# A change to a kernel

A Trainium2 kernel in raw Bass. Each change is traced through the code before it is run; then its result is given, and at the end why.

## The inputs

From the reference program:

~~~python
D_MODEL = 1024
BATCH = 1
SEQ = 256
DEPTH = 1
DEC_BATCH = 8
DEC_SEQ = 4
PAST_LEN = 2048
PAGE_SIZE = 128
D_MIX = D_MODEL
SSD_WIDTH = D_MIX // 2
SSD_HEAD_DIM = 64
SSD_HEADS = SSD_WIDTH // SSD_HEAD_DIM
SSD_GROUPS = 2
HEADS_PER_GROUP = SSD_HEADS // SSD_GROUPS
D_STATE = 128
CONV_W = 4
CONV_DIM = SSD_WIDTH + 2 * SSD_GROUPS * D_STATE
SSD_CHUNK = 128
MLP_WIDTH = D_MIX - SSD_WIDTH
MLP_HEADS = 8
MLP_HEAD_DIM = MLP_WIDTH // MLP_HEADS
MLP_CHUNK = 128
IN_DIM = SSD_WIDTH + CONV_DIM + SSD_HEADS + 2 * MLP_WIDTH
N_EXPERTS = 32
TOP_K = 4
D_FF = D_MODEL
SWIGLU_LIMIT = 7.0
SWIGLU_ALPHA = 1.702
MOE_BLOCK = 128
PLE_DIM = 256
EPS = 1e-6
kernel_name = "hymba_ssd_chunkmlp_moe_step"
~~~

The reference program's inputs, by name, type and shape:

~~~text
x_prompt: float32 [1, 256, 1024]
x_sample: float32 [8, 4, 1024]
state_ssm: float32 [1, 8, 8, 64, 128]
state_conv: float32 [1, 8, 3, 1024]
p_prompt: float32 [1, 1, 256, 256]
p_sample: float32 [1, 8, 4, 256]
norm_mix_g: float32 [1, 1024]
w_in: float32 [1, 1024, 2568]
conv_w: float32 [1, 4, 1024]
conv_b: float32 [1, 1024]
dt_bias: float32 [1, 8]
a_log: float32 [1, 8]
d_skip: float32 [1, 8]
ssd_norm_g: float32 [1, 512]
v_norm_g: float32 [1, 512]
v_norm_b: float32 [1, 512]
w_spatial: float32 [1, 8, 128, 128]
b_spatial: float32 [1, 8, 128]
mlp_out_g: float32 [1, 512]
w_out: float32 [1, 1024, 1024]
norm_moe_g: float32 [1, 1024]
w_router: float32 [1, 1024, 32]
b_router: float32 [1, 32]
w_up: float32 [1, 32, 1024, 2048]
b_up: float32 [1, 32, 2048]
w_down: float32 [1, 32, 1024, 1024]
b_down: float32 [1, 32, 1024]
norm_ple_g: float32 [1, 1024]
w_ple_gate: float32 [1, 1024, 1024]
w_ple_proj: float32 [1, 256, 1024]
norm_final_g: float32 [1024]
~~~

## The kernel

This version passes the check below. Parts that the changes do not touch are left out, as marked.

~~~python
from contextlib import ExitStack
import concourse.bass as bass
from concourse import mybir
ALU = mybir.AluOpType
ACT = mybir.ActivationFunctionType
AX_X = mybir.AxisListType.X
F32 = mybir.dt.float32
BF16 = mybir.dt.bfloat16
I32 = mybir.dt.int32
P = 128
D = 1024
KD = D // P
T_PROMPT, B_S, L_S = 256, 8, 4
T_S = B_S * L_S
T = T_PROMPT + T_S
ROWS = [128, 128, T_S]
TOK = [slice(0, 128), slice(128, 256), slice(256, T)]
NCH = 3
# ... lines 19 to 27 left out
LIMIT, ALPHA, EPS = 7.0, 1.702, 1e-6
NEG = -1e30
BIG = 3e38
def plan_psum():
    both = [(c, hf) for c in range(NCH) for hf in range(2)]
    jobs = [("gx", 1, None)]
    jobs += [(("xT", *ch), 1, None) for ch in both]
    jobs += [(("xbc", t), 2, b) for t, b in enumerate((7, 0, 1, 2))]
    jobs += [("rsb", 1, 3), ("dtT", 1, 4), ("par", 3, 5), ("dt", 3, 6), (("wT", 0), 1, 7), (("wT", 1), 1, 3), ("bT", 1, 0)]
    jobs += [("acum", 2, 4), ("acT", 1, 5), (("xbc", 4), 2, 6), ("acb2", 1, 2), ("decs", 1, 7)]
    jobs += [(("acb", q // GROUPS, q % GROUPS), 2, b) for q, b in enumerate((1, 3, 5, 0))]
    jobs += [(("xbc", t), 2, b) for t, b in ((5, 4), (6, 2), (7, 6))] + [("rep", 2, 1), (("z", 0), 1, 3)]
    jobs += [(("cv", 0), 1, 5), (("cv", 1), 1, 7)]
    jobs += [(("cb", c), 2, b) for c, b in enumerate((0, 4, 2))]
    jobs += [(("xtm", 0), 1, 6), (("btm", 0), 1, 1), (("xtm", 1), 1, 3), (("btm", 1), 1, 5), (("xtm", 2), 1, 7), (("btm", 2), 4, 0)]
    jobs += [("yos", 4, 6), (("z", 1), 1, 1)]
    jobs += [(("h0T", b), 1, (2, 3, 4, 5)) for b in range(B_S)]
    jobs += [(("st", c), 1, (7, 0)) for c in range(2)]
    jobs += [(("yd", 0), 1, 2), (("yd", 1), 1, 3), ("yo1", 1, 4), (("yd", 2), 1, 5)]
    jobs += [("zuv2", 3, 7)] + [(("ns", 0, t), 4, (2, 3, 4, 5)) for t in range(4)] + [(("v", 0), 1, 6)]
    jobs += [(("ns", 1, t), 4, (0, 1, 2, 3)) for t in range(4)] + [(("v", 1), 1, 7), ("hf", 1, 4)]
    jobs += [(("u", 0), 1, 5), (("u", 1), 1, 6)]
    few = (7, 6, 5)
    jobs += [(("cat", c, 0), 1, (2, 3, 4)) for c in ORDER] + [(("sp", n), 1, few) for n in (2, "a", "b")]
    jobs += [(("wo", 2), 4, 0)] + [(("wo", c, hf), 1, 1 + 2 * c + hf) for c in range(2) for hf in range(2)]
    jobs += [(("cat", c, 1), 1, few) for c in ORDER]
    jobs += [(("mT", 2, 0), 1, 5), (("mT", 2, 1), 1, 6), (("lgT", 2), 1, 7), (("lg", 2), 1, 0)]
    jobs += [(("mT", 0, 0), 1, 1), (("mT", 0, 1), 1, 2), (("lgT", 0), 1, 7), (("lg", 0), 1, 0), (("mT", 1, 0), 1, 5)]
# ... lines 56 to 62 stand in the diff
            place[name] = (list(full), list(free))
            continue
        if not isinstance(bank, int):
            banks = bank or tuple(range(8))
            turn[banks] = turn.get(banks, -1) + 1
            bank = banks[turn[banks] % len(banks)]
        place[name] = (bank, full[bank] + 1, free[bank], free[bank] + reads)
        full[bank] += 1
        free[bank] += reads
    return place
def build(nc, I, O):
    PS = plan_psum()
    ctx = ExitStack()
    with ctx:
# ... lines 77 to 81 left out
        h = sb("h", [P, NCH, D])
        aT = sb("aT", [P, KD, T])
# ... lines 84 to 113 left out
        ss_x, rs_x, ss_m, rs_m, ss_o, rs_o, ss_p, rs_p, ss_f, rs_f, rs_v, ss_f2 = (stat[:, n, :] for n in range(12))
# ... lines 115 to 162 left out
        rem = view(4608, NCH, D)
# ... lines 164 to 167 left out
        aT_flat = aT[:, :, :].rearrange("p k t -> p (k t)")
# ... lines 169 to 178 left out
        pp = view(17916, NCH, D)
        w_pp, prows, pT = view(17916, 2, D), view(19964, NCH, PLE), view(16844, 2, T)
# ... lines 181 to 185 left out
        pgs = view(10240, NCH, D)
        hn = view(4608, NCH, D)
        gfin = view(7680, D)
        yout = view(13312, NCH, D)
# ... lines 190 to 194 left out
        w_pg = ring[:, 0:8192].rearrange("p (k n) -> p k n", k=KD)
# ... lines 196 to 206 left out
        bank = [ctx.enter_context(nc.psum_tensor(f"bank{b}", [P, 512], F32)) for b in range(8)]
        bup_split = nc.dram_tensor("bup_split", [3, NE, 2 * FF + D], BF16, kind="Internal").ap()
        bank_full = [ctx.enter_context(nc.semaphore(f"bank_full{b}")) for b in range(8)]
        bank_free = [ctx.enter_context(nc.semaphore(f"bank_free{b}")) for b in range(8)]
        S = semaphores(
            "a_ok ach act_ready bias_in oh_ok oh_tab aex_ok anexp a0_free a0_full a1_free a1_full bmask_ok brow_in bs_in bup_in "
            "bup_parts bup_stored cmask_ok consts conv_ok cv_out dec_in dt_in sel8_ok dtabs dtadd dtexp dtln "
            "eac_ok fin_ss fss g_ok g_ready gex gf_in gl_ok g_in rdiag_ok rs_ok zuv_ok tap_ok nac_ok rsg_ok rsv_ok vz_ok pbr_in h0_in h0t_used hf_out hfin hss ident_ok idle_ok "
# ... lines 215 to 217 left out
            "gm_in pre_ok root_ok xact_ok xdtd_ok xt_full xt_ready y_full y_ok y_out ygs yn_ok yo_ok ysb_ok z_in")
# ... lines 219 to 233 left out
            b, _, _, after = PS[name]
            eng.wait_ge(bank_free[b], after)
        def scatter_reads(j):
            return sum(2 if SCATTER[m][0] == 2 else 1 for m in range(j % 2, j + 1, 2))
        def freed(name):
            return bank_free[PS[name][0]]
        PP, PP_BANK = [(2, None), (0, 0), (0, 1), (1, 0), (1, 1)], [3, 5, 6, 7, 0]
        PAIRS = BODY * MID // 2
# ... lines 242 to 248 stand in the diff
        hs3 = lambda ap: ap.rearrange("p (h d) -> p h d", d=HD)
        def over(ap, shape):
            return ap.unsqueeze(2).to_broadcast(shape)
        block = ctx.enter_context(nc.Block())
        @block.sync
        def _(sp):
            xr = I["x_prompt"].rearrange("a (c p) d -> p (a c) d", p=P)
# ... lines 256 to 371 left out
            for x in range(BODY):
                fetch(n_more * NE + BODY * last + x, BODY * last + x, x)
            sp.wait_ge(S["up_full"], n_pass * (2 * NE))
            wpg = I["w_ple_gate"][0].rearrange("(k p) n -> p k n", p=P)
            for q in range(2):
                sp.dma_start(w_pg[:, 4 * q:4 * q + 4, :], wpg[:, 4 * q:4 * q + 4, :]).then_inc(pw_in[q], 16)
            sp.wait_ge(S["h_ok"], 6)
            sp.dma_start(gfin, I["norm_final_g"].partition_broadcast(P)).then_inc(S["gf_in"], 16)
# ... lines 380 to 386 stand in the diff
                    else:
                        sp.dma_start(O["y_sample"].rearrange("b s d -> (b s) d")[:, half], yout[0:T_S, 2, half])\
                          .then_inc(S["y_out"], 16)
            sp.wait_ge(S["y_out"], 32 * NCH)
        @block.gpsimd
        def _(pool):
            n_done = [0]
            def step(ins):
                n_done[0] += 1
                ins.then_inc(S["pch"], 1)
                pool.wait_ge(S["pch"], n_done[0])
# ... lines 398 to 458 left out
            pool.dma_start(O["new_conv_prompt"][0, 0], cv[T_S - 3:T_S, :]).then_inc(S["cv_out"], 16)
            for t in range(1, L_S):
                at = 2 * T_S - B_S + B_S * t
                pool.dma_start(O["new_conv_sample"][0, :, t - 1, :], cv[at:at + B_S, :]).then_inc(S["cv_out"], 16)
# ... lines 463 to 465 left out
            pool.dma_start(O["new_ssm_sample"][0].rearrange("b h q n -> b (h q) n").rearrange("b (t p) n -> p b t n", p=P),
                           h0).then_inc(S["ns_out"], 16)
            stored(pool, "hf")
            pool.dma_start(O["new_ssm_prompt"][0, 0].rearrange("h q n -> (h q) n").rearrange("(t p) n -> p t n", p=P),
                           xdt[:, 0, :].rearrange("p (t n) -> p t n", t=4)).then_inc(S["hf_out"], 16)
            pool.wait_ge(S["vn_ok"], 3)
            pool.dma_start(O["new_chunk_v_sample"][0].rearrange("b s d -> (b s) d"), vs[0:T_S, 2, :])\
# ... lines 473 to 493 left out
            def row_rstd(n):
                c = ORDER[n]
                out, sums = rs_o[:, c:c + 1], ss_o[:, c:c + 1]
                v, t = nwt[:, 0, 0:1], nwt[:, 1, 0:1]
                pool.wait_ge(S["hss"], n + 1)
                step(pool.tensor_scalar(v, sums, 1.0 / D, EPS, ALU.mult, ALU.add))
# ... lines 500 to 519 left out
        def _(pe):
            def open_bank(name):
                b, _, before, _ = PS[name]
                if before:
                    pe.wait_ge(bank_free[b], before)
                return bank[b]
            def close_bank(name, mm):
                mm.then_inc(bank_full[PS[name][0]], 1)
# ... lines 528 to 534 left out
            o = open_bank("gx")
            for k in range(KD):
                mm = pe.transpose(o[:, k:k + 1], prow[0:1, k * P:(k + 1) * P], ident[0:1, 0:1])
            close_bank("gx", mm)
            def transposed(name, src, c, k0=0):
                o = open_bank(name)
# ... lines 541 to 544 left out
                close_bank(name, mm)
            def rows_product(tag, c, w, ks=range(KD), first=True, last=True, src=aT, halves=(0, 1), split=False):
                for hf in ((None,) if c == 2 else halves):
                    name = (tag, 2) if c == 2 else (tag, c, hf)
                    o = open_bank(name) if first else bank[PS[name][0]]
                    sums = 2 if split and c == 2 else 1
                    for k in ks:
                        start, stop = first and k - ks[0] < sums, last and ks[-1] - k < sums
                        for f in ((0, 1) if c == 2 else (hf,)):
                            at = T_S * (2 * (k % sums) + f)
                            out = o[at:at + T_S, :] if c == 2 else o[:, :]
                            mm = pe.matmul(out, src[:, k, TOK[c]], w[:, k, 512 * f:512 * f + 512], start=start, stop=stop)
                    if last:
                        close_bank(name, mm)
# ... lines 559 to 565 left out
            def cleared(name):
                o = open_bank(name)
                pe.matmul(o[:, :], idle_rows[:, 0:P], idle_rows[:, 0:512], start=True, stop=True)
                return o
            def project_xbc(ts, ks=range(KD)):
                for t in ts:
                    o = open_bank(("xbc", t)) if ks[0] == 0 else bank[PS[("xbc", t)][0]]
                    for k in ks:
                        pe.wait_ge(xbc_in[k // 2], 16)
                        mm = pe.matmul(o[:, 0:T], w_xbc[:, k, t * P:(t + 1) * P], aT[:, k, :],
                                       start=(k == 0), stop=(k == KD - 1))
                    if ks[-1] == KD - 1:
                        close_bank(("xbc", t), mm)
# ... lines 579 to 585 left out
            o = open_bank("rsb")
            for c in range(NCH):
                mm = pe.matmul(o[:, TOK[c]], ones[0:ROWS[c], :], rdiag[0:ROWS[c], c, 0:ROWS[c]], start=True, stop=True)
            close_bank("rsb", mm)
            pe.wait_ge(S["dt_in"], 16)
            o = cleared("dtT")
            for k in range(KD):
                at = T_S * (k % 4)
                mm = pe.matmul(o[at:at + HEADS, 0:T], w_dt[:, k, :], aT[:, k, :], start=(k < 4), stop=(k >= 4))
            close_bank("dtT", mm)
            pe.wait_ge(S["par_in"], 16 * 7)
            o = open_bank("par")
# ... lines 598 to 601 left out
            close_bank("par", mm)
# ... lines 603 to 605 left out
            o = open_bank("dt")
            for c in range(NCH):
                mm = pe.matmul(o[0:ROWS[c], 8 * c:8 * c + 8], dtT[:, TOK[c]], sel8, start=True, stop=True)
            close_bank("dt", mm)
            project_xbc((1, 2), range(4, 8))
            pe.wait_ge(S["wmask"], 1)
            for q in range(2):
                o = open_bank(("wT", q))
                for j in range(4):
                    mm = pe.transpose(o[:, j * P:(j + 1) * P], wsp[:, 4 * q + j, :], ident[:, :])
                close_bank(("wT", q), mm)
            pe.wait_ge(S["bs_in"], 16)
            o = open_bank("bT")
            close_bank("bT", pe.transpose(o[:, 0:MHEADS], bsn[0:MHEADS, :], ident[0:MHEADS, 0:MHEADS]))
# ... lines 620 to 622 left out
            o = open_bank("acum")
# ... lines 624 to 627 left out
            close_bank("acum", mm)
# ... lines 629 to 633 left out
            close_bank("acT", mm)
            project_xbc((4,))
            pe.wait_ge(S["a_ok"], 1)
            o = open_bank("acb2")
# ... lines 638 to 640 left out
            close_bank("acb2", mm)
            pe.wait_ge(S["aex_ok"], 1)
            o = open_bank("decs")
            for t in range(4):
                mm = pe.matmul(o[:, 8 * t:8 * t + 8], aex[0:T_S, t * P:(t + 1) * P], seq_s[:, :], start=True, stop=True)
            close_bank("decs", mm)
            stored(pe, "acT")
            outs = [open_bank(("acb", q // GROUPS, q % GROUPS)) for q in range(4)]
            for q in range(4):
                r = slice(T_S * q, T_S * q + T_S)
                mm = pe.matmul(outs[q][:, :], ones[r, :], bd[r, :], start=True, stop=True)
                close_bank(("acb", q // GROUPS, q % GROUPS), mm)
# ... lines 653 to 655 left out
            o = open_bank("rep")
            pe.matmul(o[0:T_S, 0:32], rep4[:, :], wspT[0:L_S, :, 0:L_S], start=True, stop=True)
            mm = pe.matmul(o[0:T_S, 32:40], rep4[:, :], bsp[0:L_S, :], start=True, stop=True)
            close_bank("rep", mm)
            def project_step(tag, n, c, k):
                if k == 0:
                    pe.wait_ge(S[tag + "_in"], 16)
                    open_bank((tag, c))
                mm = pe.matmul(bank[PS[(tag, c)][0]][:, :], aT[:, k, TOK[c]], w_zuv[n][:, k, :],
# ... lines 665 to 758 left out
            close_bank("zuv2", mm)
# ... lines 760 to 765 left out
            o = open_bank("hf")
            for t in range(4):
                mm = pe.transpose(o[:, t * P:(t + 1) * P], hs2[:, t * P:(t + 1) * P], ident[:, :])
            close_bank("hf", mm)
# ... lines 770 to 776 left out
            o = open_bank(("sp", 2))
# ... lines 778 to 780 left out
            close_bank(("sp", 2), mm)
            pe.wait_ge(S["vn_ok"], 3)
            for q in range(2):
                o = open_bank(("sp", "ab"[q]))
# ... lines 785 to 788 left out
                close_bank(("sp", "ab"[q]), mm)
# ... lines 790 to 806 left out
            def turned_logits(c, ks=range(KD)):
                o = open_bank(("lgT", c)) if ks[0] == 0 else bank[PS[("lgT", c)][0]]
                for k in ks:
# ... lines 810 to 812 left out
                    mm = pe.matmul(o[at:at + NE, 0:ROWS[c]], wrt[:, k, :], aT[:, k, TOK[c]], start=(k < 4), stop=(k >= 4))
                if ks[-1] == KD - 1:
                    close_bank(("lgT", c), mm)
            def logits(c):
                stored(pe, ("lgT", c))
                o = open_bank(("lg", c))
                close_bank(("lg", c), pe.matmul(o[0:ROWS[c], 0:NE], lgs[:, TOK[c]], sel32, start=True, stop=True))
# ... lines 820 to 846 left out
            o = open_bank("pos")
# ... lines 848 to 850 left out
            close_bank("pos", mm)
# ... lines 852 to 878 left out
            o = open_bank("pos1")
# ... lines 880 to 886 left out
            close_bank("pos1", mm)
# ... lines 888 to 915 left out
            def scatter(m, jobs):
                for j in jobs:
# ... lines 918 to 921 left out
                    for f in ((hf,) if c < 2 else (0, 1)):
                        mm = pe.matmul(o[:, :] if c < 2 else o[T_S * f:T_S * f + T_S, :], gselT[:, TOK[c]],
                                       ysb[:, 512 * f:512 * f + 512], start=True, stop=True)
                    mm.then_inc(s_full[j % 2], 1)
            def expert(q, x, add_before, first=False):
# ... lines 927 to 953 left out
                if odd:
                    pe.wait_ge(S["g_ok"], i + 1)
                    pe.wait_ge(S["a1_free"], 3 * m + 2)
                    for c in range(NCH):
                        mm = pe.transpose(bank[7][:, TOK[c]], gsel[0:ROWS[c], c, :], ident[0:ROWS[c], 0:ROWS[c]])
# ... lines 959 to 995 left out
            for k in range(2):
                for c in range(NCH):
                    mm = pe.transpose(bank[k][:, TOK[c]], prows[0:ROWS[c], c, k * P:(k + 1) * P], ident[0:ROWS[c], 0:ROWS[c]])
# ... lines 999 to 1004 left out
            for (c, hf), b in zip(PP, PP_BANK):
                for k in range(2):
                    for f in ((0, 1) if c == 2 else (hf,)):
                        out = bank[b][T_S * f:T_S * f + T_S, :] if c == 2 else bank[b][:, :]
                        mm = pe.matmul(out, pT[:, k, TOK[c]], w_pp[:, k, 512 * f:512 * f + 512],
# ... lines 1010 to 1022 left out
            for j, ((c, hf), b) in enumerate(zip(SCATTER, LAST_BANK)):
                for f in ((hf,) if c < 2 else (0, 1)):
                    mm = pe.matmul(bank[b][:, :] if c < 2 else bank[b][T_S * f:T_S * f + T_S, :], gselT[:, TOK[c]],
# ... lines 1026 to 1030 left out
                transposed(("nT", c, 1), h, c, 4)
            for c in ORDER:
                stored(pe, ("nT", c, 0))
                stored(pe, ("nT", c, 1))
                if c == 2:
                    pe.wait_ge(pw_in[0], 16)
                    rows_product("pg", 2, w_pg, range(4), last=False, split=True)
                    pe.wait_ge(pw_in[1], 16)
# ... lines 1039 to 1050 stand in the diff
            def step(ins):
                n_done[0] += 1
                ins.then_inc(S["ach"], 1)
                act.wait_ge(S["ach"], n_done[0])
            act.dma_start(prow[0:1, :], I["norm_mix_g"]).then_inc(S["g_in"], 16)
            act.dma_start(prow[1:25, :], I["state_conv"][0].rearrange("b k n -> (b k) n")).then_inc(S["par_in"], 16)
            act.dma_start(prow[25:29, :], I["conv_w"][0]).then_inc(S["par_in"], 16)
            act.dma_start(prow[29:30, :], I["conv_b"]).then_inc(S["par_in"], 16)
            act.dma_start(prow[30:31, 0:SSD], I["ssd_norm_g"]).then_inc(S["par_in"], 16)
            act.dma_start(prow[30:31, SSD:D], I["mlp_out_g"]).then_inc(S["par_in"], 16)
# ... lines 1061 to 1075 left out
            act.activation(rsb, o[:, 0:T], ACT.Copy).then_inc(freed("rsb"), 1)
            o = filled(act, "dtT")
            act.activation(dtT, o[:, 0:T], ACT.Copy).then_inc(freed("dtT"), 1)
            o = filled(act, "par")
            act.wait_ge(freed("par"), PS["par"][2] + 2)
            act.activation(xps[:, :, 0:3, :],
                           o[:, 0:33 * KD].rearrange("p (k n) -> p k n", k=KD)[:, :, 1:25]
                           .rearrange("p k (b j) -> p k j b", b=B_S), ACT.Copy).then_inc(freed("par"), 1)
# ... lines 1084 to 1087 left out
            def first_tap(t):
                stored(act, ("xbc", t))
                for out, src in zip(conv_out(t), (xp[:, t, 0:T_PROMPT], xps[:, t, 0:L_S, :])):
                    act.activation(out, src, ACT.Identity, bias=pf[:, t, 4:5], scale=pf[:, t, 0:1]).then_inc(S["tap_ok"], 1)
            first_tap(0)
            act.wait_ge(S["dtabs"], 1)
            act.activation(dtb, dta, ACT.Exp, scale=-1.0).then_inc(S["dtexp"], 1)
# ... lines 1095 to 1100 left out
            for q in range(2):
                o = filled(act, ("wT", q))
                act.activation(wspT[:, 4 * q:4 * q + 4, :].rearrange("p h i -> p (h i)"), o[:, :], ACT.Copy)\
# ... lines 1104 to 1112 left out
            def decays(c, g):
                stored(act, ("acb", c, g))
                for hh in range(HPG * g, HPG * g + HPG):
                    act.activation(lmat[c][:, hh, :], lmat[c][:, hh, :], ACT.Exp, bias=nacum[:, c, hh:hh + 1])\
# ... lines 1117 to 1124 left out
            for hh in range(HEADS):
                act.activation(lmat_s[:, hh, :], lmat_s[:, hh, :], ACT.Exp, bias=nacum_s[:, hh:hh + 1]).then_inc(S["lexp"], 1)
            first_tap(7)
            def conv_silu(ts):
                for t in ts:
# ... lines 1130 to 1134 left out
            act.activation(zs[:, 0, :], o[:, :], ACT.Silu, scale=rs_x[:, 0:1]).then_inc(freed(("z", 0)), 1)
            for hf in range(2):
                o = filled(act, ("cv", hf))
                act.activation(cv[0:CV_ROWS, 512 * hf:512 * hf + 512], o[0:CV_ROWS, :], ACT.Copy).then_inc(freed(("cv", hf)), 1)
            for c in range(NCH):
                r = slice(0, ROWS[c])
                o = filled(act, ("xtm", c))
                act.activation(xs[r, c, :], o[r, :], ACT.Copy).then_inc(freed(("xtm", c)), 1)
                o = filled(act, ("btm", c))
                if c < 2:
                    act.activation(btm[r, c, :, :].rearrange("p g n -> p (g n)"), o[r, 0:256], ACT.Copy)\
                       .then_inc(freed(("btm", c)), 1)
                else:
                    for t in range(4):
                        g = t // 2
                        act.activation(b4[T_S * t:T_S * t + T_S, :], o[r, N_ST * g:N_ST * g + N_ST], ACT.Copy)\
                           .then_inc(freed(("btm", c)), 1)
            def gelu(name, c, dst):
                o = filled(act, (name, c))
                act.activation(dst[:, c, :], o[:, :], ACT.Gelu_apprx_tanh, scale=rs_x[:, c:c + 1]).then_inc(freed((name, c)), 1)
            for b in range(B_S):
# ... lines 1156 to 1158 left out
                act.activation(h0t[:, b % 4, :], o[:, :], ACT.Copy).then_inc(freed(("h0T", b)), 1)
            o = filled(act, ("z", 1))
            act.activation(zs[:, 1, :], o[:, :], ACT.Silu, scale=rs_x[:, 1:2]).then_inc(freed(("z", 1)), 1)
# ... lines 1162 to 1177 left out
            for c in ORDER:
                r = slice(0, ROWS[c])
                for g in range(GROUPS):
                    part = xs[r, c, 256 * g:256 * g + 256]
                    act.activation(part, part, ACT.Copy, scale=rs_g[r, 2 * c + g:2 * c + g + 1]).then_inc(S["yn_ok"], 1)
            gelu("v", 1, vs)
            o = filled(act, "hf")
            act.activation(xdt[:, 0, :], o[:, :], ACT.Copy).then_inc(freed("hf"), 1)
            act.wait_ge(S["rsv_ok"], 1)
            for c in ORDER:
                r = slice(0, ROWS[c])
                act.activation(vs[r, c, :], vs[r, c, :], ACT.Identity, bias=nmr[r, c:c + 1], scale=rs_v[r, c:c + 1])\
# ... lines 1190 to 1193 left out
            for n, c in enumerate(ORDER):
                r = slice(0, ROWS[c])
                act.wait_ge(S["mix_ok"], n + 1)
                squares(junk[r, :], us[r, c, :], ss_m[r, c:c + 1], "mss", n)
            def row_squares(n):
# ... lines 1199 to 1202 left out
                squares(rem[r, c, :], h[r, c, :], ss_o[r, c:c + 1], "hss", n)
            def half_squares(hf):
                stored(act, ("wo", 1, hf))
                half = slice(512 * hf, 512 * hf + 512)
                squares(rem[:, 1, half], h[:, 1, half], (ss_o, ss_f2)[hf][:, 1:2], "hss", 2 + hf)
            def part(n, k):
                c = ORDER[n]
                r = slice(0, ROWS[c])
                if k == 0:
                    act.wait_ge(S["rso_ok"], n + 1)
                    act.activation(mbs[r, :] if c == 2 else mbf[:, c, 0, :], h[r, c, :], ACT.Copy,
                                   scale=rs_o[r, c:c + 1]).then_inc(S["m1_ok"], 1)
                else:
                    act.wait_ge(S["r1_ok"], n + 1)
                    r1 = slice(T_S, 2 * T_S) if c == 2 else r
                    act.activation(mbs[r1, :] if c == 2 else mbf[:, c, 1, :], rem[r1, c, :], ACT.Copy).then_inc(S["m2_ok"], 1)
            def logits_out(c):
                o = filled(act, ("lgT", c))
                act.activation(lgs[:, TOK[c]], o[:, 0:ROWS[c]], ACT.Copy).then_inc(freed(("lgT", c)), 1)
            def gate_exp(n):
# ... lines 1223 to 1225 left out
                act.activation(ex[r, c, 0:NE], lgt[r, c, 0:NE], ACT.Exp, bias=top4[r, c, 7:8]).then_inc(S["gex"], 1)
# ... lines 1227 to 1237 left out
            act.activation(aT[:, 0:4, TOK[1]], o[:, :].rearrange("p (k t) -> p k t", k=4), ACT.Copy).then_inc(freed(("mT", 1, 0)), 1)
            act.activation(rs_m[:, 0:1], ss_x[:, 1:2], ACT.Sqrt)
# ... lines 1240 to 1242 left out
            act.activation(rs_m[:, 0:1], ss_f2[:, 1:2], ACT.Sqrt, bias=ss_o[:, 1:2], scale=1.0 / D).then_inc(S["root_ok"], 1)
# ... lines 1244 to 1251 left out
            def expert(q, x):
                i, m, odd = BODY * q + x, 2 * q + x // 2, x % 2
                act.wait_ge(S["act_ready"], 2 * i + 1)
                for n in range(2):
                    act.wait_ge(S["g_ready"], 2 * i + 1 + n)
                    act.activation(sq[:, 256 * n:256 * n + 256], sg[:, 256 * n:256 * n + 256], ACT.Sigmoid,
                                   scale=ALPHA).then_inc(S["sig_ready"], 1)
                if odd:
                    act.wait_ge(S["a1_full"], 3 * m + 2)
                    act.activation(gselT, bank[7][:, 0:T], ACT.Copy).then_inc(S["a1_free"], 1)
                act.wait_ge(S["y_full"], i + 1)
                act.wait_ge(S["a0_full"], i + 1)
                act.activation(actT[:, 0:2, :, :].rearrange("p f a s -> p (f a s)"), bank[3][:, 0:2 * P], ACT.Copy)\
                   .then_inc(S["a0_free"], 1)
                act.wait_ge(S["a1_full"], 3 * m + 2 * odd + 1)
                act.activation(actT[:, 2:4, :, :].rearrange("p f a s -> p (f a s)"), bank[7][:, 0:2 * P], ACT.Copy)\
                   .then_inc(S["a1_free"], 1)
                act.wait_ge(S["y_full"], i + 2)
                act.activation(ysb[CAP * odd:CAP * odd + CAP, 0:512], bank[4][0:CAP, :], ACT.Copy)\
# ... lines 1271 to 1276 left out
            for k in range(2):
                act.wait_ge(S["pt_full"], k + 1)
                act.activation(pT[:, k, :], bank[k][:, 0:T], ACT.Copy).then_inc(S["pt_free"], 1)
            act.wait_ge(S["pp_full"], 5)
            for hf in range(2):
                act.activation(pp[0:T_S, 2, 512 * hf:512 * hf + 512], bank[PP_BANK[0]][T_S * hf:T_S * hf + T_S, :], ACT.Copy)\
                   .then_inc(S["pp_free"], 1)
            act.activation(pp[:, 0, 512:], bank[PP_BANK[2]][:, :], ACT.Copy).then_inc(S["pp_free"], 1)
# ... lines 1285 to 1289 left out
            jt = view(3072, D)
# ... lines 1291 to 1295 left out
            for hf in range(2):
                half = slice(512 * hf, 512 * hf + 512)
                act.wait_ge(S["pg_sum"], hf + 1)
                act.activation(pgs[0:T_S, 2, half], pgs[0:T_S, 2, half], ACT.Sigmoid, scale=rs_p[0:T_S, 2:3])\
# ... lines 1300 to 1302 left out
            def gate_0(hf):
                o = filled(act, ("pg", 0, hf))
                act.activation(pgs[:, 0, 512 * hf:512 * hf + 512], o[:, :], ACT.Sigmoid, scale=rs_p[:, 0:1])\
                   .then_inc(freed(("pg", 0, hf)), 1)
            def row_end(n, hf):
                c = ORDER[n]
                r = slice(0, ROWS[c])
                half = slice(512 * hf, 512 * hf + 512)
                act.wait_ge(S["hfin"], 2 * n + hf + 1)
                squares(jt[r, half], h[r, c, half], (ss_f, ss_f2)[hf][r, c:c + 1], "fin_ss", 2 * n + hf)
# ... lines 1313 to 1315 left out
            row_end(1, 0)
            gate_0(1)
            row_end(1, 1)
            def last_gate(n):
                o = filled(act, ("pg", 1, n))
                piece = PIECES[n]
                act.activation(pgs[:, 1, piece], o[:, 0:piece.stop - piece.start], ACT.Sigmoid, scale=rs_p[:, 1:2])\
                   .then_inc(freed(("pg", 1, n)), 1)
# ... lines 1324 to 1342 stand in the diff
            n_done = [0]
            def put(ins):
                n_done[0] += 1
                ins.then_inc(S["vch"], 1)
                return n_done[0]
            def after(n):
                dve.wait_ge(S["vch"], n)
            def step(ins):
                after(put(ins))
            tt, ts, stt = dve.tensor_tensor, dve.tensor_scalar, dve.scalar_tensor_tensor
            def rstd(out, sums, total, sem=None):
                w = out.shape[-1]
                v, t = nwt[:, 0, 0:w], nwt[:, 1, 0:w]
                step(ts(v, sums, 1.0 / total, EPS, ALU.mult, ALU.add))
                step(ts(out.bitcast(I32), v.bitcast(I32), -0.5, float(0x5f3759df), ALU.mult, ALU.add))
                if w == 1:
                    step(ts(v, v, -0.5, None, ALU.mult))
# ... lines 1360 to 1381 left out
            def turned(tag, g, order):
                for c, hf in order:
                    o = filled(dve, (tag, c, hf))
                    n = ROWS[c]
                    tt(aT[:, 4 * hf:4 * hf + 4, TOK[c]], o[:, 0:4 * n].rearrange("p (k t) -> p k t", k=4),
# ... lines 1387 to 1390 left out
            rstd(rs_x, ss_x, D, "rs_ok")
            dve.wait_ge(S["rs_ok"], 1)
            for c in range(NCH):
                r = slice(0, ROWS[c])
                ts(rdiag[r, c, 0:ROWS[c]], ident[r, 0:ROWS[c]], rs_x[r, c:c + 1], None, ALU.mult).then_inc(S["rdiag_ok"], 1)
            for n in range(1, 3):
                n_rep = put(dve.tensor_copy(rs_x[T_S * n:T_S * n + T_S, 2:3], rs_x[0:T_S, 2:3]))
# ... lines 1398 to 1407 left out
            def convolve(t):
# ... lines 1409 to 1413 left out
                for j in range(1, 4):
                    for n in range(2):
# ... lines 1416 to 1420 left out
                        else:
                            last[n] = put(ins)
# ... lines 1423 to 1433 left out
            ts(dtc, dtb, 1.0, None, ALU.add).then_inc(S["dtadd"], 1)
            dve.wait_ge(S["dtadd"], 1)
            n = put(ts(dta, dtc, -1.0, None, ALU.add))
# ... lines 1437 to 1440 left out
            step(ts(dtc, dta, 0.0, None, ALU.is_equal))
# ... lines 1442 to 1453 left out
            for t in range(4):
                n_seq = put(dve.tensor_copy(seq4[T_S * t:T_S * t + T_S, :], seq_s[:, :]))
# ... lines 1456 to 1466 left out
            ts(nacum, acum[:, 0:2, :], -1.0, None, ALU.mult).then_inc(S["nac_ok"], 1)
            ts(nacum_s, acum[0:T_S, 2, :], -1.0, None, ALU.mult).then_inc(S["nac_ok"], 1)
# ... lines 1469 to 1509 left out
            for c in range(NCH):
# ... lines 1511 to 1520 left out
                n_skip = put(tt(hs3(xs[r, c, :]), hs3(xs[r, c, :]), over(pb[r, 16:24], [n, HEADS, HD]), ALU.mult))
# ... lines 1522 to 1535 left out
            n_yos = put(tt(hs3(yoff2[0:T_S, :]), hs3(yoff2[0:T_S, :]), over(eac[0:T_S, 2, :], [T_S, HEADS, HD]), ALU.mult))
# ... lines 1537 to 1572 left out
            def v_stats(c):
                r = slice(0, ROWS[c])
                stored(dve, ("v", c) if c < 2 else "zuv2")
                return put(dve.bn_stats(bn[r, c, :], vs[r, c, :]))
# ... lines 1577 to 1581 left out
            ts(o[three, :], o[three, :], rs_x[three, 2:3], None, ALU.mult).then_inc(S["zuv_ok"], 1)
# ... lines 1583 to 1590 left out
            for c in range(NCH):
                r = slice(0, ROWS[c])
                n = put(dve.bn_aggr(mv[r, c, :], bn[r, c, :]))
# ... lines 1594 to 1597 left out
            for n, c in enumerate(ORDER):
                r = slice(0, ROWS[c])
                dve.wait_ge(S["vz_ok"], n + 1)
                n_gain = put(tt(vs[r, c, :], vs[r, c, :], vgb[r, 0, :], ALU.mult))
# ... lines 1602 to 1625 left out
            for n, c in enumerate(ORDER):
                r = slice(0, ROWS[c])
                dve.wait_ge(S["mss"], n + 1)
                rstd(rs_m[:, c:c + 1], ss_m[:, c:c + 1], MLP)
                ts(us[r, c, :], us[r, c, :], rs_m[r, c:c + 1], None, ALU.mult).then_inc(S["m_ok"], 1)
# ... lines 1631 to 1647 left out
            def rest(n, k):
# ... lines 1649 to 1652 left out
                if k == 1:
                    dve.wait_ge(S["m1_ok"], n + 1)
                    stt(rem[r1, c, :], h[r, c, :], rs_o[r, c:c + 1], parts[0][r, :],
# ... lines 1656 to 1659 left out
            def turned_rows(c, halves=(0, 1)):
                for hf in halves:
                    o = filled(dve, ("mT", c, hf))
                    n = ROWS[c]
                    dve.tensor_copy(aT[:, 4 * hf:4 * hf + 4, TOK[c]], o[:, 0:4 * n].rearrange("p (k t) -> p k t", k=4))\
                       .then_inc(freed(("mT", c, hf)), 1)
            def choose(n):
# ... lines 1667 to 1670 left out
                stt(lgt[r, c, 0:NE], o[r, 0:NE], rs_o[r, c:c + 1], brow[r, :], ALU.mult, ALU.add).then_inc(freed(("lg", c)), 1)
# ... lines 1672 to 1676 left out
                ts(top4[r, c, 7:8], top8[r, c, 0:1], -1.0, None, ALU.mult).then_inc(S["ngm_ok"], 1)
# ... lines 1678 to 1687 left out
            def places(p, cs=slice(0, NCH)):
                return put(ts(pos_t[:, cs, NE * p:NE * p + NE], prk[:, cs, 0:NE], float(-1 - CAP * p), None, ALU.add))
# ... lines 1690 to 1704 left out
            pre, pre2 = ss_o[:, 1:2], nwt[:, 0, 2:3]
            dve.wait_ge(S["hss"], 3)
            step(ts(pre, pre, 1.0 / D, EPS, ALU.mult, ALU.add))
            ts(pre2, pre, -0.5, None, ALU.mult).then_inc(S["pre_ok"], 1)
            choose(1)
            dve.wait_ge(S["mask_ok"], 2)
            put(tt(mask_0, mask_b[:, 0, 0:1], rs_o[:, 0:1], ALU.mult))
            n_cols = put(dve.tensor_copy(mask_2, mask_b[0:T_S, 2, 0:1]))
            residual(2, (1,))
            def select_2(t):
                ts(sel[T_S * t:T_S * t + T_S, 0, 2, :], iota[0:T_S, :], pos[0:T_S, NE:NE + 1], mask_2, ALU.is_equal, ALU.mult)\
# ... lines 1716 to 1718 left out
            ts(sel_rs[:, 0, :], iota[:, :], pos[:, 0:1], mask_0, ALU.is_equal, ALU.mult).then_inc(S["sel0_ok"], 1)
# ... lines 1720 to 1722 left out
            root, half_v, t = rs_o[:, 1:2], nwt[:, 0, 0:1], nwt[:, 1, 0:1]
            n_half = put(ts(half_v, ss_f2[:, 1:2], -0.5 / D, pre2, ALU.mult, ALU.add))
            select_2(1)
            dve.wait_ge(S["root_ok"], 1)
            n = put(dve.reciprocal(root, rs_m[:, 0:1]))
            select_2(2)
            after(n)
            n = put(stt(t, root, half_v, root, ALU.mult, ALU.mult))
            put(dve.memset(sel[3 * T_S:, 0, 2, :], 0.0))
# ... lines 1732 to 1735 left out
            step(tt(mask_rs, mask_b[:, 1, 0:1], rs_o[:, 1:2], ALU.mult))
            o = filled(dve, "pos1")
            ts(sel_rs[:, 1, :], iota[:, :], o[:, 0:1], mask_rs, ALU.is_equal, ALU.mult)\
# ... lines 1739 to 1769 left out
            step(ts(npf[0:1, 1:PASSES], thr[:, :], npf[0:1, 0:1], None, ALU.is_lt))
            step(dve.tensor_reduce(npf[0:1, 5:6], npf[0:1, 1:PASSES], AX_X, ALU.add))
            step(ts(npf[0:1, 6:7], npf[0:1, 5:6], 1.0, None, ALU.add))
            dve.tensor_copy(npi[:, 1:2], npf[0:1, 5:6]).then_inc(S["npass_ok"], 1)
            dve.tensor_copy(npi[:, 0:1], npf[0:1, 6:7]).then_inc(S["npass_ok"], 1)
            for n, c in enumerate(ORDER):
# ... lines 1776 to 1780 left out
                step(ts(gat[r, c, 0:NE], gat[r, c, 0:NE], grec[r, c:c + 1], None, ALU.mult))
            for p in range(PASSES):
                if p:
                    places(p)
                n = put(dve.tensor_copy(gate_t[:, :, NE * p:NE * p + NE], gat[:, :, 0:NE]))
# ... lines 1786 to 1797 left out
            def expert(q, x, add_before):
# ... lines 1799 to 1806 left out
                for n in range(2):
                    dve.wait_ge(S["up_full"], 2 * i + 1 + n)
                    cols = bank[n][:, :].rearrange("p (f two) -> p f two", two=2)
                    half = slice(256 * n, 256 * n + 256)
                    ts(sg[:, half], cols[:, :, 0], LIMIT, None, ALU.min).then_inc(S["g_ready"], 1)
                    ts(sl[:, half], cols[:, :, 1], LIMIT, -LIMIT, ALU.min, ALU.max).then_inc(S["up_free"], 1)
                    dve.wait_ge(S["up_free"], 2 * i + 2 + n)
                    stt(sl[:, half], sl[:, half], 1.0, sg[:, half], ALU.add, ALU.mult).then_inc(S["gl_ok"], 1)
                    dve.wait_ge(S["gl_ok"], 2 * i + 1 + n)
                    dve.wait_ge(S["sig_ready"], 2 * i + 1 + n)
                    tt(act_h[:, half], sl[:, half], sq[:, half], ALU.mult).then_inc(S["act_ready"], 1)
# ... lines 1818 to 1842 left out
            rstd(rs_p[:, 2:3], ss_p[:, 2:3], D, "rs_p_ok")
            dve.wait_ge(S["fss"], 3)
            dve.wait_ge(S["rs_p_ok"], 1)
            rstd(rs_p[:, 0:2], ss_p[:, 0:2], D, "rs_p_ok")
            def gated(n, halves=(0, 1)):
                c = ORDER[n]
                r = slice(0, ROWS[c])
                for hf in halves:
                    half = slice(512 * hf, 512 * hf + 512)
                    if c == 2:
                        dve.wait_ge(S["pg_sig"], hf + 1)
                    else:
                        stored(dve, ("pg", c, hf))
                    step(tt(pgs[r, c, half], pgs[r, c, half], pp[r, c, half], ALU.mult))
                    tt(h[r, c, half], h[r, c, half], pgs[r, c, half], ALU.add).then_inc(S["hfin"], 1)
            def final(n):
                c = ORDER[n]
                r = slice(0, ROWS[c])
                dve.wait_ge(S["fin_ss"], 2 * n + 2)
                step(tt(ss_f[:, c:c + 1], ss_f[:, c:c + 1], ss_f2[:, c:c + 1], ALU.add))
                rstd(rs_f[:, c:c + 1], ss_f[:, c:c + 1], D)
                for hf in range(2):
                    half = slice(512 * hf, 512 * hf + 512)
                    stt(yout[r, c, half], h[r, c, half], rs_f[r, c:c + 1], gfin[r, half], ALU.mult, ALU.mult)\
                        .then_inc(S["yo_ok"], 1)
            o = filled(dve, ("pg", 2))
            for hf in range(2):
                half = slice(512 * hf, 512 * hf + 512)
                dve.tensor_copy(pgs[0:T_S, 2, half], o[T_S * hf:T_S * hf + T_S, :]).then_inc(freed(("pg", 2)), 1)
            for hf in range(2):
                half = slice(512 * hf, 512 * hf + 512)
                dve.wait_ge(freed(("pg", 2)), PS[("pg", 2)][2] + 1 + hf)
                tt(pgs[0:T_S, 2, half], pgs[0:T_S, 2, half], o[T_S * (2 + hf):T_S * (3 + hf), :], ALU.add)\
                    .then_inc(S["pg_sum"], 1)
            gated(0)
            gated(1, (0,))
            dve.wait_ge(S["gf_in"], 16)
            final(0)
            gated(1, (1,))
            final(1)
            for n, piece in enumerate(PIECES):
                stored(dve, ("pg", 1, n))
# ... lines 1885 to 1901 stand in the diff
            step(stt(t, root, half_v, root, ALU.mult, ALU.mult))
# ... lines 1903 to 1909 stand in the diff
        "w_ple_gate", "w_ple_proj", "norm_final_g"]
_OUTS = [("y_prompt", (1, T_PROMPT, D)), ("y_sample", (B_S, L_S, D)),
         ("new_ssm_prompt", (1, 1, HEADS, HD, N_ST)), ("new_conv_prompt", (1, 1, 3, CONV)),
         ("new_ssm_sample", (1, B_S, HEADS, HD, N_ST)), ("new_conv_sample", (1, B_S, 3, CONV)),
         ("new_chunk_v_sample", (1, B_S, L_S, MLP))]
def kernel(**inputs):
    import numpy as _np
    import concourse.bacc as _bacc
# ... lines 1918 to 1920 left out
    for name in _INS:
        a = _np.ascontiguousarray(inputs[name])
        arrays[f"in_{name}_dram"] = a
        ins[name] = nc.dram_tensor(f"in_{name}_dram", a.shape, mybir.dt.from_np(a.dtype), kind="ExternalInput").ap()
# ... lines 1925 to 1929 left out
~~~

## The check

Each version is built for the chip and then run in the instruction-level simulator with its race detector on. The run must end, and the outputs must be finite and agree with the reference within bounds. A version can fail by a data race, a semaphore race, a deadlock, NaN or inf, wrong values, a read of memory that it has not written, or a refusal by the build. The simulator fills memory that was never written with NaN and refuses most reads of bytes that still belong to an earlier tile. The race detector takes semaphore waits and drains, with what follows from them, as order. Queue order serves between TensorE's matmuls and transposes, except in the row-tile case below; on another engine it does not order a compute instruction's write after an earlier compute instruction's read, whatever the distance. It also counts as data races, when nothing orders them, two engines on one PSUM bank and 32-partition quadrant, reads included; two matmuls from different row tiles of one tiling mode into one bank and quadrant; and two Pool instructions in which different Q7 cores both read or both write the same 16 partitions, the cores being counted from each operand's start partition. A wait on an engine's compute instruction covers its earlier compute instructions. Most reads of SBUF or PSUM bytes last written under another tensor's name are refused, padding included.

## Change 1, to the kernel above

~~~diff
--- before.py
+++ after.py
@@ -56,7 +56,7 @@
     jobs += [("pos", 4, 6), (("mT", 1, 1), 1, 7), (("lgT", 1), 1, 3), (("lg", 1), 1, 4), ("pos1", 3, 3), ("end_moe", 0, None)]
     jobs += [(("nT", 2, 0), 1, 2), (("nT", 2, 1), 1, 4), (("nT", 0, 0), 1, 7), (("nT", 0, 1), 1, 5)]
     jobs += [(("nT", 1, 0), 1, 6), (("nT", 1, 1), 1, 0)]
-    jobs += [(("pg", 2), 2, 3)] + [(("pg", *ch), 1, b) for ch, b in (((0, 0), 1), ((0, 1), 2), ((1, 0), 4), ((1, 1), 5), ((1, 2), 6))]
+    jobs += [(("pg", 2), 2, 3)] + [(("pg", *ch), 1, b) for ch, b in (((0, 0), 1), ((0, 1), 2), ((1, 0), 4), ((1, 1), 5), ((1, 2), 6), ((1, 3), 0))]
     place, full, free, turn = {}, [0] * 8, [0] * 8, {}
     for name, reads, bank in jobs:
         if name == "end_moe":
@@ -242,7 +242,8 @@
         BANK_END = PS["end_moe"]
         LAST_BANK = [5, 6, 0, 1, 3]
         XT0_BANKS = (2, 5)
-        PIECES = [slice(0, 512), slice(512, 768), slice(768, 1024)]
+        SPLIT = 384
+        PIECES = [slice(0, 512), slice(512, 768), slice(768, 896), slice(896, 1024)]
         N_CONST = 9
         CV_ROWS = T_S + (L_S + 3) * B_S
         CH = [(c, hf) for c in range(NCH) for hf in range(2)]
@@ -380,7 +381,7 @@
             ypr = O["y_prompt"].rearrange("a (c p) d -> p (a c) d", p=P)
             for n, c in enumerate(ORDER):
                 for hf in ((1,) if c == 1 else (0, 1)):
-                    half = slice(512 * hf, 512 * hf + 512)
+                    half = slice(SPLIT, D) if c == 1 else slice(512 * hf, 512 * hf + 512)
                     sp.wait_ge(S["yo_ok"], 5 if c == 1 else 2 * n + hf + 1)
                     if c < 2:
                         sp.dma_start(ypr[:, c, half], yout[:, c, half]).then_inc(S["y_out"], 16)
@@ -1039,12 +1040,12 @@
                     rows_product("pg", 2, w_pg, range(4, 8), first=False, split=True)
                 else:
                     rows_product("pg", c, w_pg, halves=(0, 1) if c == 0 else (0,))
-            for n in range(2):
-                o = open_bank(("pg", 1, 1 + n))
+            for n in range(1, len(PIECES)):
+                o = open_bank(("pg", 1, n))
                 for k in range(KD):
-                    mm = pe.matmul(o[:, 0:256], aT[:, k, TOK[1]], w_pg[:, k, 512 + 256 * n:768 + 256 * n],
+                    mm = pe.matmul(o[:, 0:PIECES[n].stop - PIECES[n].start], aT[:, k, TOK[1]], w_pg[:, k, PIECES[n]],
                                    start=(k == 0), stop=(k == KD - 1))
-                close_bank(("pg", 1, 1 + n), mm)
+                close_bank(("pg", 1, n), mm)
         @block.scalar
         def _(act):
             n_done = [0]
@@ -1324,19 +1325,17 @@
             def last_squares(n):
                 act.wait_ge(S["hfin"], 5 + n)
                 squares(jt[:, PIECES[n]], h[:, 1, PIECES[n]], (ss_f, ss_f2, ss_m)[n][:, 1:2], "fin_ss", 4 + n)
-            last_gate(0)
-            last_squares(0)
-            last_gate(1)
-            last_squares(1)
-            last_gate(2)
+            for n in range(len(PIECES) - 1):
+                last_gate(n)
+                last_squares(n)
+            last_gate(len(PIECES) - 1)
             act.activation(rs_m[:, 2:3], ss_p[:, 1:2], ACT.Sqrt)
-            last_squares(2)
-            act.wait_ge(S["fin_ss"], 7)
+            act.wait_ge(S["fin_ss"], 8)
             act.wait_ge(S["pre_ok"], 2)
-            act.activation(rs_m[:, 0:1], ss_m[:, 1:2], ACT.Sqrt, bias=rs_o[:, 0:1], scale=1.0 / D).then_inc(S["root_ok"], 1)
+            act.activation(rs_m[:, 0:1], ss_o[:, 1:2], ACT.Sqrt, bias=rs_o[:, 0:1], scale=1.0 / D).then_inc(S["root_ok"], 1)
             act.wait_ge(S["rs_p_ok"], 3)
-            step(act.activation(yout[:, 1, 0:512], yout[:, 1, 0:512], ACT.Copy, scale=rs_f[:, 1:2]))
-            act.dma_start(O["y_prompt"].rearrange("a (c p) d -> p (a c) d", p=P)[:, 1, 0:512], yout[:, 1, 0:512])\
+            step(act.activation(yout[:, 1, 0:SPLIT], yout[:, 1, 0:SPLIT], ACT.Copy, scale=rs_f[:, 1:2]))
+            act.dma_start(O["y_prompt"].rearrange("a (c p) d -> p (a c) d", p=P)[:, 1, 0:SPLIT], yout[:, 1, 0:SPLIT])\
                .then_inc(S["y_out"], 16)
         @block.vector
         def _(dve):
@@ -1885,17 +1884,21 @@
                 step(tt(pgs[:, 1, piece], pgs[:, 1, piece], pp[:, 1, piece], ALU.mult))
                 tt(h[:, 1, piece], h[:, 1, piece], pgs[:, 1, piece], ALU.add).then_inc(S["hfin"], 1)
                 dve.wait_ge(S["hfin"], 5 + n)
+                if n == len(PIECES) - 1:
+                    dve.tensor_tensor_reduce(pgs[:, 1, piece], h[:, 1, piece], h[:, 1, piece], 1.0, 0.0,
+                                             ALU.mult, ALU.add, ss_o[:, 1:2]).then_inc(S["fin_ss"], 1)
                 n_gain = put(tt(yout[:, 1, piece], h[:, 1, piece], gfin[:, piece], ALU.mult))
-                if n == 1:
-                    dve.wait_ge(S["fin_ss"], 6)
+                if n == len(PIECES) - 2:
+                    dve.wait_ge(S["fin_ss"], 7)
                     pre, pre2 = rs_o[:, 0:1], rs_o[:, 1:2]
                     step(tt(ss_f[:, 1:2], ss_f[:, 1:2], ss_f2[:, 1:2], ALU.add))
+                    step(tt(ss_f[:, 1:2], ss_f[:, 1:2], ss_m[:, 1:2], ALU.add))
                     ts(pre, ss_f[:, 1:2], 1.0 / D, EPS, ALU.mult, ALU.add).then_inc(S["pre_ok"], 1)
                     dve.wait_ge(S["pre_ok"], 2)
                     step(ts(pre2, pre, -0.5, None, ALU.mult))
             root, half_v, t = rs_m[:, 1:2], nwt[:, 0, 0:1], nwt[:, 1, 0:1]
-            dve.wait_ge(S["fin_ss"], 7)
-            n_half = put(ts(half_v, ss_m[:, 1:2], -0.5 / D, pre2, ALU.mult, ALU.add))
+            dve.wait_ge(S["fin_ss"], 8)
+            n_half = put(ts(half_v, ss_o[:, 1:2], -0.5 / D, pre2, ALU.mult, ALU.add))
             dve.wait_ge(S["root_ok"], 2)
             step(dve.reciprocal(root, rs_m[:, 0:1]))
             after(n_half)
@@ -1903,7 +1906,7 @@
             after(n_gain)
             stt(rs_f[:, 1:2], t, 1.5, root, ALU.add, ALU.mult).then_inc(S["rs_p_ok"], 1)
             dve.wait_ge(S["rs_p_ok"], 3)
-            ts(yout[:, 1, 512:1024], yout[:, 1, 512:1024], rs_f[:, 1:2], None, ALU.mult).then_inc(S["yo_ok"], 1)
+            ts(yout[:, 1, SPLIT:D], yout[:, 1, SPLIT:D], rs_f[:, 1:2], None, ALU.mult).then_inc(S["yo_ok"], 1)
 _INS = ["x_prompt", "x_sample", "state_ssm", "state_conv", "p_prompt", "p_sample", "norm_mix_g", "w_in", "conv_w",
         "conv_b", "dt_bias", "a_log", "d_skip", "ssd_norm_g", "v_norm_g", "v_norm_b", "w_spatial", "b_spatial",
         "mlp_out_g", "w_out", "norm_moe_g", "w_router", "b_router", "w_up", "b_up", "w_down", "b_down", "norm_ple_g",
~~~

### Trace

1. The diff, hunk by hunk.
 - `plan_psum`: adds job `("pg", 1, 3)`, one read, bank 0.
 - Constants: `SPLIT = 384`; `PIECES` becomes four slices, 0:512, 512:768, 768:896, 896:1024.
 - SP: the store for c == 1 takes `yout[:, 1, 384:1024]`.
 - PE: the piece loop runs n = 1, 2, 3, with widths taken from `PIECES`.
 - ACT: three gate/squares pairs, then gate 3; `last_squares` for the last piece goes; the wait on `fin_ss` becomes 8; the Sqrt reads `ss_o[:, 1:2]`; scaling and store of `yout` take 0:384.
 - DVE: for the last piece a `tensor_tensor_reduce` into `pgs` and `ss_o[:, 1:2]` increments `fin_ss`; the partial sum moves to n == 2 with a wait of 7 and a third term `ss_m`; the last wait is 8.
 - DVE end: the scaling takes 384:1024.

2. Bank 0. After `"end_moe"` the printed jobs on bank 0 are `("nT", 1, 1)` and then `("pg", 1, 3)`. With F the free count before the first, `place` gives `("nT", 1, 1)` the values before = F, after = F+1, and gives the new job before = F+1, after = F+2. PE's `open_bank(("pg", 1, 3))` waits for `bank_free[0] >= F+1`, so the reader of the transposes has finished. That reader stands in lines not printed, apart from the body of `turned`, but its plan entry is unchanged. `last_gate(3)` increments `freed` once, which matches one read. Could a later `LAST_BANK` or `PP_BANK` use of bank 0 meet it? Those come before the nT transposes in PE's code, and the nT job already reused the bank, so the new group lies behind it.

3. PE pieces. For n = 1 the out width is 256 with `w_pg[:, k, 512:768]`; for n = 2 it is 128 with 768:896; for n = 3 it is 128 with 896:1024. Piece 0 comes from `rows_product("pg", c, w_pg, ... (0,))`, whose name is `("pg", 1, 0)`. Every group uses its own bank (4, 5, 6, 0), starts with `start=(k == 0)` and stops at k = 7. The page on PSUM says a `first_mm` matmul clears the written bits over its bank and the quadrants it writes; no second group is open in bank 0, so no partial sum is lost. All 1024 columns are covered once.

4. ACT sequence by hand.
 - `last_gate(0)`: `pgs` 0:512. `last_squares(0)`: waits `hfin >= 5`, fills `ss_f[:, 1]`, `fin_ss` count 5.
 - `last_gate(1)`, `last_squares(1)`: `hfin >= 6`, `ss_f2`, count 6.
 - `last_gate(2)`, `last_squares(2)`: `hfin >= 7`, `ss_m`, count 7.
 - `last_gate(3)`: reads `o[:, 0:128]` of bank 0.
 The tuple `(ss_f, ss_f2, ss_m)[n]` is indexed 0 to 2 only, so it does not run out. The body of `squares` is left out; its index argument 4+n continues the earlier 0 to 3.

5. Can the cross waits close a cycle? DVE at n adds into `h` after `stored(dve, ("pg", 1, n))`, which needs gate n. Gate n+1 stands behind squares n, which needs `hfin >= 5+n`, incremented by DVE's n-th add. At n == 2 DVE waits for `fin_ss >= 7`; squares 2 needs `hfin >= 7`, which DVE has already incremented four lines above in the same trip (earlier halves give 4, pieces 0 to 2 give 7). ACT does not need gate 3 for it. At n == 3 DVE needs gate 3, which ACT reaches after squares 2. ACT then waits for `fin_ss >= 8` and `pre_ok >= 2`; both come from DVE trips 2 and 3, neither of which needs ACT's Sqrt. No cycle.

6. Is `fin_ss` now met by mixed increments? ACT gives seven, DVE one. DVE's one is issued in trip 3, after DVE itself waited for 7 in trip 2, so that wait can be met only by ACT's seven. The wait for 8 on both engines needs all eight. The earlier waits in `final`, 2 and 4, precede the DVE increment too. No wait has two ways of being met.

7. The new instruction: `dve.tensor_tensor_reduce(pgs[:, 1, piece], h..., h..., 1.0, 0.0, ALU.mult, ALU.add, ss_o[:, 1:2])`. Out and both inputs are SBUF with 128 partitions and 128 columns, so the inputs start in one quadrant and the page on VectorE's hang rule is not touched. Its operand order cannot be checked against another printed call; read as out, two inputs, scale, initial value, two ops and accumulator, the sum is Σh² from 0.0. The Trainium skill does not say how this builder call arranges its arguments, so some doubt stays.

8. Does the write of `pgs` overwrite a value still needed? The add `tt(h, h, pgs)` read it and incremented `hfin`; DVE then runs `dve.wait_ge(S["hfin"], 5 + n)` = 8 before the reduce. That wait also makes the fresh `h` visible, which matters because the VectorE page warns that the drain does not protect a same-engine read after a write. ACT's sigmoid write of the piece is ordered by `stored`.

9. `ss_o[:, 1:2]` held the `pre` of the router step. Its readers are ACT's Sqrt with `bias=ss_o[:, 1:2]`, ended by `root_ok` 1 for which DVE waited, and DVE's `ts(pre2, pre, ...)`, which carries an increment to `pre_ok`. DVE's many later completed waits on its own instructions cover that read. Among the printed lines no other reader of column 1 follows, so the reuse is free. The later readers, `half_v` and ACT's Sqrt, both stand after `fin_ss >= 8`.

10. The arithmetic. At n == 2: `ss_f += ss_f2` as a step, then `ss_f += ss_m` as a step, then `pre = ss_f / D + EPS`, which holds columns 0:896. Sqrt gives sqrt(`ss_o`/D + `pre`), with `ss_o` holding 896:1024. `half_v = -0.5/D * ss_o + pre2` and `pre2 = -0.5 * pre`, so the Newton step sees the same total. No column is counted twice. `pre` in `rs_o[:, 0:1]` reaches ACT by `pre_ok` 2, and `pre2` is a step before its use.

11. `yout`. Each piece writes `yout` through `n_gain = put(...)`; after the loop `n_gain` is piece 3's number, and `after(n_gain)` precedes the `stt` that raises `rs_p_ok` to 3. ACT waits for 3 and scales 0:384; DVE waits for 3 and scales 384:1024. The two ranges are disjoint and abut. ACT's DMA follows its `step`; SP's DMA waits for `yo_ok >= 5` (two rows of two, then one). `y_out` gets six DMAs of 16 = 96, equal to `32 * NCH`.

12. The dummy Sqrt into `rs_m[:, 2:3]` now stands before the wait for 8 with no squares behind it; the real Sqrt writes column 0 and DVE's `root` is column 1, so the columns do not meet.

13. Forecast: no printed line gives a race, a stall or a wrong sum. The riskiest new access is the reduce over `pgs`, `h` and `ss_o[:, 1:2]`, closed by `dve.wait_ge(S["hfin"], 5 + n)` before it and `dve.wait_ge(S["fin_ss"], 8)` after it. What doubt is left lies in that call's argument order and in the unprinted `squares`. The version should pass.

Verdict before the run: it passes the check (chance of passing: 84 in 100).

### Result

The version passed the check. It also gave the right result on a Trainium2 chip.

## Why change 1 passed

A near version failed with a data race:

~~~text
PsumBankConflict: PSUM bank conflict (core 0): PE WRITE(bank3) and the earlier DVE READ(bank3) both use PSUM bank 3, partitions 64-95, and nothing orders them: the earlier instruction is DVE instruction #916 and engine PE is only synchronized with DVE instructions through #915.
Prior Instruction I-5898 : DVE TensorTensor wait:S[bank_free3]>=25 out=[dt.float32@arena_set+12288:[[21504, 32], [1, 512]]] in=[dt.float32@arena_set+12288:[[21504, 32], [1, 512]], dt.float32@bank3_set+32768:[[512, 32], [1, 512]]] op=AluOpType.add  update:S[pg_sum]++1
[cut]
~~~

From that version to this one:

~~~diff
--- before.py
+++ after.py
@@ -57,5 +57,5 @@
     jobs += [(("nT", 2, 0), 1, 2), (("nT", 2, 1), 1, 4), (("nT", 0, 0), 1, 7), (("nT", 0, 1), 1, 5)]
     jobs += [(("nT", 1, 0), 1, 6), (("nT", 1, 1), 1, 0)]
-    jobs += [(("pg", 2), 2, 3)] + [(("pg", *ch), 1, b) for ch, b in (((0, 0), 1), ((0, 1), 2), ((1, 0), 4), ((1, 1), 5), ((1, 2), 6), ((1, 3), 3))]
+    jobs += [(("pg", 2), 2, 3)] + [(("pg", *ch), 1, b) for ch, b in (((0, 0), 1), ((0, 1), 2), ((1, 0), 4), ((1, 1), 5), ((1, 2), 6), ((1, 3), 0))]
     place, full, free, turn = {}, [0] * 8, [0] * 8, {}
     for name, reads, bank in jobs:
~~~

The easiest place to break was the bank given to the new job `(("pg", *ch), 1, b)` with `ch = (1, 3)`. Here `plan_psum` gives it bank 0, whose previous job in the printed plan is `("nT", 1, 1)` with one counted read. `open_bank` then waits for exactly that read, so the matmul follows the bank's previous use in the plan. The body of that reader is partly left out.

The near version differs in one character, bank 3 instead of 0. Bank 3 holds `("pg", 2)`, planned with 2 reads. DVE reads it four times: two copies that increment `freed(("pg", 2))`, then two adds of `o[T_S * (2 + hf):T_S * (3 + hf), :]` that increment only `S["pg_sum"]`.

The message agrees. The add waits for `bank_free3 >= 25`, which is `PS[("pg", 2)][2] + 1 + hf` with hf = 0, so the base is 24 and the plan's end is 26. That end is met by the second copy, likely #915. The add, #916, reads partitions 64-95 and stays unordered with PE's write. The rule, from the message and the PSUM page, is that two engines may not be unordered on one bank and quadrant. In the passing plan no later job uses bank 3, so the uncounted adds harm nothing.

The trace in hindsight. Step 2 decided it: bank 0, one read, `("nT", 1, 1)` before it. It rested partly on that reader's left-out lines. It did not see that bank 3's plan omits two of four reads, because it looked only at the bank chosen.

Step 5: "already incremented four lines above" is false. The increment stands seven lines above the wait for 7.

Step 7 guessed the argument order of `tensor_tensor_reduce`; the result settles that doubt, as the values agreed in the simulator and on the chip. Step 4 left the body of `squares` open; the pass shows no fault there. Step 13 ranked the reduce as the riskiest access, whereas the near version's failure shows that the bank choice was the tight place.

To carry over. When a new PSUM group is given a bank through a count of frees, check that every read of the bank's previous group is counted or otherwise waited for; here two DVE reads raise a different semaphore.
